# A change to a kernel

A Trainium2 kernel in Tile. Each change is traced through the code before it is run; then its result is given, and at the end why.

## The inputs

From the reference program:

~~~python
D_MODEL = 1024
BATCH = 1
SEQ = 1024
DEPTH = 2
DEC_BATCH = 1
DEC_SEQ = 512
PAST_LEN = 128
N_MIXERS = 2
HEAD_DIM = 64
E_MIX = D_MODEL
A_GROUPS = ((128, 1), (512, 4), (2048, 16))
N_GROUPS_A = len(A_GROUPS)
H_A = E_MIX // HEAD_DIM
BLK_A = 64
QKV_A = 3 * N_GROUPS_A * E_MIX
IN_A = QKV_A + E_MIX
H_B = E_MIX // HEAD_DIM
KV_B = 4
REP_B = H_B // KV_B
WIN_B = 128
BLK_B = 128
DQ_B = H_B * HEAD_DIM
DKV_B = KV_B * HEAD_DIM
IN_B = DQ_B + 2 * DKV_B + E_MIX
N_LAYERS_A = (DEPTH + 1) // 2
N_LAYERS_B = DEPTH // 2
DEEPNORM_ALPHA = (2.0 * DEPTH) ** 0.25
DEEPNORM_BETA = (8.0 * DEPTH) ** -0.25
LN_EPS = 1e-5
kernel_name = "hybrid_dilated_swa_gqa_encoder"
_drawn_inputs = setup_inputs
def setup_inputs(seed: int = 0) -> dict:
    key = jax.random.key(seed)
    ks = jax.random.split(key, 15)
    f32 = jnp.float32
    d_sc = D_MODEL ** -0.5
    e_sc = E_MIX ** -0.5
    return {
        "x_prompt": jax.random.normal(ks[0], (BATCH, SEQ, D_MODEL), f32),
        "x_sample": jax.random.normal(ks[1], (DEC_BATCH, DEC_SEQ, D_MODEL), f32),
        "c_prompt": jax.random.normal(ks[2], (BATCH, D_MODEL), f32),
        "c_sample": jax.random.normal(ks[3], (DEC_BATCH, D_MODEL), f32),
        "w_mod": jax.random.normal(ks[4], (DEPTH, D_MODEL, 3 * D_MODEL), f32) * (0.5 * d_sc),
        "b_mod": jax.random.normal(ks[5], (DEPTH, 3 * D_MODEL), f32) * 0.01,
        "ln_g": 1.0 + 0.02 * jax.random.normal(ks[6], (DEPTH, D_MODEL), f32),
        "ln_b": 0.02 * jax.random.normal(ks[7], (DEPTH, D_MODEL), f32),
        "w_in_a": jax.random.normal(ks[8], (N_LAYERS_A, D_MODEL, IN_A), f32) * d_sc,
        "w_out_a": jax.random.normal(ks[9], (N_LAYERS_A, E_MIX, D_MODEL), f32) * (e_sc * DEEPNORM_BETA),
        "w_in_b": jax.random.normal(ks[10], (N_LAYERS_B, D_MODEL, IN_B), f32) * d_sc,
        "w_out_b": jax.random.normal(ks[11], (N_LAYERS_B, E_MIX, D_MODEL), f32) * (e_sc * DEEPNORM_BETA),
        "sink_b": jax.random.normal(ks[12], (N_LAYERS_B, H_B), f32),
    }
def setup_inputs(seed=0):
    import zlib
    import numpy as np
    out = dict(_drawn_inputs(seed))
    spreads = {}
    factors = {'b_mod': 32.658, 'sink_b': 33.016}
    for name, (base, spread) in spreads.items():
        noise = np.random.default_rng([zlib.crc32(name.encode()), seed]).standard_normal(out[name].shape)
        drawn = base * np.exp(spread * noise) if base else spread * noise
        out[name] = __import__('jax').numpy.asarray(drawn.astype(out[name].dtype))
    for name, factor in factors.items():
        out[name] = (out[name] * factor).astype(out[name].dtype)
    return out
~~~

## The kernel

This version passes the check below. Parts that the changes do not touch are left out, as marked.

~~~python
from collections import deque
from contextlib import ExitStack
import numpy as np
import concourse.bass as bass
import concourse.tile as tile
from concourse import mybir
from concourse._compat import with_exitstack
F32 = mybir.dt.float32
F32R = mybir.dt.float32r
AF = mybir.ActivationFunctionType
ALU = mybir.AluOpType
D = 1024
NK = D // 128
NP = 8
NH = 16
DH = 64
ALPHA = 4.0 ** 0.25
EPS = 1e-5
SLOTS = 6
NSLAB = 37
HUGE = 8e30
SLOPES = [float(np.float32(2.0 ** (-8.0 * i / NH))) for i in range(1, NH + 1)]
def patterns():
# ... lines 24 to 26 left out
    for S in (1024, 512):
# ... lines 28 to 30 left out
        for a in range(4 // nr):
            q = (rp >= nr * a) & (rp < nr * a + nr)
            rel = np.abs((rp + 4 * j)[None, :] - (rp + 4 * j)[q][:, None])
            out.append(fill(4.0 * rel, rel <= 64))
            rel = np.abs(j[q][None, :] - j[q][:, None])
            out.append(fill(16.0 * rel, (rp[q][None, :] == rp[q][:, None]) & (rel <= 64)))
    q = np.arange(128)[:, None]
    rel = np.abs(np.arange(256)[None, :] - 64 - q)
    out.append(fill(1.0 * rel, rel <= 64))
    rel = np.abs(np.arange(384)[None, :] - 128 - q)
    out.append(fill(1.0 * rel, rel <= 128))
    return np.ascontiguousarray(np.concatenate(out, axis=1))
P23 = {1024: 0, 512: 768}
PG1 = 1024
PB = 1280
NPAT = 1664
class Slabs:
# ... lines 48 to 50 left out
    def get(self, dtype=F32, shape=(128, 1024)):
        assert self.free, [t.name for _, t in self.of.values()]
        i = self.free.popleft()
        self.low = min(self.low, len(self.free))
        self.n += 1
        t = self.pool.tile(list(shape), dtype, tag=f"slab{i}", name=f"s{self.n}_{i}")
        self.of[id(t)] = (i, t)
        return t
    def put(self, *tiles):
        for t in tiles:
            i, _ = self.of.pop(id(t))
            self.free.append(i)
@with_exitstack
def trunk(ctx: ExitStack, tc: tile.TileContext, x_p, x_s, c_p, c_s, w_mod, b_mod, ln_g, ln_b,
          w_in_a, w_out_a, w_in_b, w_out_b, sink_b, pat_d, id_d, y_p, y_s):
    nc = tc.nc
    PSUM = bass.MemoryType.PSUM
    const = ctx.enter_context(tc.tile_pool(name="const", bufs=1))
    wk = ctx.enter_context(tc.tile_pool(name="wk", bufs=2))
    wp = ctx.enter_context(tc.tile_pool(name="wp", bufs=2))
    slab_pool = ctx.enter_context(tc.tile_pool(name="slabs", bufs=1))
    dram = ctx.enter_context(tc.tile_pool(name="scratch", bufs=1, space=bass.MemoryType.DRAM))
    pj = ctx.enter_context(tc.tile_pool(name="pj", bufs=2, space=PSUM))
    ps_s = ctx.enter_context(tc.tile_pool(name="ps_s", bufs=2, space=PSUM))
    ps_t = ctx.enter_context(tc.tile_pool(name="ps_t", bufs=2, space=PSUM))
    ps_o = ctx.enter_context(tc.tile_pool(name="ps_o", bufs=2, space=PSUM))
    slabs = Slabs(slab_pool, NSLAB)
    TOK = {"p": 1024, "s": 512}
    REQ = {"p": 0, "s": 1}
    x_in = {("p", 0): x_p[0], ("s", 0): x_s[0]}
    for r in "ps":
        x_in[r, 1] = dram.tile([TOK[r], D], F32, name=f"x1_{r}")
    y_out = {"p": y_p[0], "s": y_s[0]}
# ... lines 84 to 90 stand in the diff
    modT = [const.tile([128, 2, 24], F32, name=f"modT{l}") for l in range(2)]
    bT = [const.tile([128, 24], F32, name=f"bT{l}") for l in range(2)]
    delayed = []
    queues = []
    now = [0]
# ... lines 96 to 107 left out
    def after(n, f):
        delayed.append((now[0] + n, f))
    class Queue:
        def __init__(self, tasks, slots):
            self.left, self.n, self.slots, self.t, self.done = deque(tasks), len(tasks), slots, 0, 0
        def step(self):
            f = self.left.popleft()
            self.done += 1
            if f is not None:
                f()
    def spread(tasks, slots):
        q = Queue(tasks, slots)
        queues.append(q)
        return q
# ... lines 122 to 136 left out
    def load_c():
        rows = slabs.get()
        crow = rows[0:16, 0:128]
        nc.sync.dma_start(crow[0:8], c_p[0].rearrange("(k p) -> k p", p=128))
        nc.sync.dma_start(crow[8:16], c_s[0].rearrange("(k p) -> k p", p=128))
        return rows
    def make_sc(rows):
        crow, th = rows[0:16, 0:128], rows[0:16, 128:256]
        nc.scalar.activation(th, crow, AF.Tanh, scale=0.5)
        nc.vector.scalar_tensor_tensor(th, th, 1.0, crow, ALU.add, ALU.mult)
        nc.vector.tensor_scalar(th, th, 0.5, None, ALU.mult)
        t = ps_t.tile([128, 512], F32, tag="t", name="t")
        nc.tensor.transpose(t[:, 0:16], th, ident[0:16, 0:16])
        nc.vector.memset(sc, 0.0)
        nc.vector.tensor_copy(sc[:, :, 0:2].rearrange("p k r -> p r k"),
                              t[:, 0:16].rearrange("p (r k) -> p r k", r=2))
    def load_b(l, rows):
        brow = rows[0:24, 256 + 128 * l:384 + 128 * l]
        nc.sync.dma_start(brow, b_mod[l].rearrange("(k p) -> k p", p=128))
        return brow
    def make_b(l, brow):
# ... lines 158 to 170 stand in the diff
            for par in range(2):
                for c in range(2):
                    g = 2 * c + par
                    k = 2 * i + par
                    nc.tensor.matmul(a[32 * g:32 * g + 32, :], lhsT=sc[:, k, :],
                                     rhs=ts[k][:, c * 512:(c + 1) * 512],
                                     start=(i == 0), stop=(i == NK // 2 - 1),
                                     tile_position=(0, 32 * g))
        slabs.put(*ts)
        m = wk.tile([128, 512], F32, tag="stg", name="modrow")
        nc.scalar.activation(m, a, AF.Copy)
        return m
    def mod_tr(l, third, m):
        t = ps_t.tile([128, 4, 128], F32, tag="t", name="t")
        for cb in range(4):
            nc.tensor.transpose(t[:, cb, :], m[:, cb * 128:(cb + 1) * 128], ident)
        u = wk.tile([128, 4, 128], F32, tag="stg", name="modcol")
        nc.scalar.activation(u, t, AF.Copy)
        v = u.rearrange("p b (c q r) -> p q r c b", c=2, q=2)
        bb = bT[l][:, third * 8:third * 8 + 8].rearrange("p (c b) -> p c b", c=2)
        for r in range(2):
            o = modT[l][:, r, third * 8:third * 8 + 8]
            oo = o.rearrange("p (c b) -> p c b", c=2)
            nc.vector.tensor_tensor(oo, v[:, 0, r], v[:, 1, r], ALU.add)
            nc.vector.tensor_tensor(oo, oo, bb, ALU.add)
            if third == 1:
                nc.vector.tensor_scalar(o, o, 1.0, None, ALU.add)
    U = {}
    def u_alloc(r, l, h):
        for k in range(NK):
            U[r, l, h, k] = slabs.get(F32R, (128, 2, 512))
    def u_free(r, l, h=None):
        for q in range(TOK[r] // 512) if h is None else [h]:
            for k in range(NK):
                slabs.put(U.pop((r, l, q, k)))
    def u_make(r, l, h, k, xs, b0=0):
        n = len(xs)
        t = ps_t.tile([128, 4, 128], F32, tag="t", name="t")
        for b in range(n):
            nc.tensor.transpose(t[:, b, :], xs[b][:, k * 128:(k + 1) * 128], ident)
        s = wk.tile([128, 512], F32, tag="stg", name="ustg")[:, :128 * n]
        m = modT[l][:, REQ[r], :]
        nc.scalar.activation(s, t[:, :n].rearrange("p b t -> p (b t)"), AF.Identity,
                             bias=m[:, k:k + 1], scale=m[:, 8 + k:9 + k])
        u = U[r, l, h, k][:, :, 128 * b0:128 * (b0 + n)]
        nc.vector.tensor_copy(u[:, 0], s)
        nc.vector.tensor_tensor(u[:, 1], s, u[:, 0].bitcast(F32), ALU.subtract)
    def load_x(r, l, h, b0=0, n=4):
        xs = []
        for b in range(b0, b0 + n):
            t = slabs.get()
            o = h * 512 + b * 128
            nc.sync.dma_start(t, x_in[r, l][o:o + 128, :])
            xs.append(t)
        return xs
    plan = []
    def chunk(src, groups, pre=None, post=None, lo=nc.gpsimd):
        plan.append([src, groups, pre, post, lo])
    raw_t, w_t = {}, {}
    def w_load(i):
        if i < len(plan):
            t = wp.tile([128, NK, 128], F32, tag="raw", name="raw", bufs=2)
            nc.sync.dma_start(t, plan[i][0].rearrange("(k p) c -> p k c", p=128))
            raw_t[i] = t
    def w_split(i):
        if i < len(plan):
            t = raw_t.pop(i)
            hi = wp.tile([128, NK, 128], F32R, tag="hi", name="hi")
            lo = wp.tile([128, NK, 128], F32R, tag="lo", name="lo")
            nc.scalar.activation(hi, t, AF.Copy)
            plan[i][4].tensor_tensor(lo, t, hi.bitcast(F32), ALU.subtract)
            w_t[i] = (hi, lo)
    def run_plan():
        for i, (src, groups, pre, post, _) in enumerate(plan):
            if pre:
                pre()
            w_load(i + 2)
            hi, lo = w_t.pop(i)
            for gi, (rhs, evac) in enumerate(groups):
                a = pj.tile([128, 512], F32, tag="a", name="a")
                n = 0
                for k in range(NK):
                    for w, part in ((hi, 0), (hi, 1), (lo, 0)):
                        nc.tensor.matmul(a, lhsT=w[:, k, :], rhs=rhs(k, part),
                                         start=(n == 0), stop=(n == 3 * NK - 1))
                        n += 1
                        if n % 4 == 0 and n < 3 * NK:
                            slot()
                            if gi == 0 and n == 8:
                                w_split(i + 1)
                evac(a)
                slot()
            if post:
                post()
    def u_rhs(r, l, h):
        return lambda k, part: U[r, l, h, k][:, part]
    class Step:
# ... lines 268 to 279 stand in the diff
            s.P.append(p)
        nc.vector.tensor_scalar(nm, s.st[:, s.b, :, 0], -1.0, None, ALU.mult)
        for h in range(2):
            p = s.P[h]
            nc.scalar.activation(p[:, :s.n], p[:, :s.n], AF.Exp, bias=nm[:, h:h + 1],
                                 accum_out=s.st[:, s.b, h, 1:2])
    def att_b(s):
        s.PT = []
        for h in range(2):
            t = ps_t.tile([128, 4, 128], F32, tag="t", name="t")
            pt = wk.tile([128, 3, 128], F32, tag="PT", name="PT", bufs=4)
            for i, (c0, n, r0, _) in enumerate(s.keys):
                nc.tensor.transpose(t[0:r0 + n, i, :], s.P[h][:, c0 - r0:c0 + n], ident)
            i = 0
            while i < len(s.keys):
                _, n, r0, _ = s.keys[i]
                j = i + 1
                while n == 128 and j < len(s.keys) and s.keys[j][1] == 128:
                    j += 1
                if h == 0:
                    nc.scalar.activation(pt[r0:r0 + n, i:j], t[r0:r0 + n, i:j], AF.Copy)
                else:
                    nc.vector.tensor_copy(pt[r0:r0 + n, i:j], t[r0:r0 + n, i:j])
                i = j
            s.PT.append(pt)
    def att_c(s):
        o = ps_o.tile([128, 128], F32, tag="o", name="o")
        last = len(s.keys) - 1
        for i, (_, n, r0, v) in enumerate(s.keys):
            for h in range(2):
# ... lines 310 to 328 stand in the diff
        return t
    class Pack:
        def __init__(self, S, names, dtype):
            per = 1024 // S
            self.tiles = [slabs.get(dtype, (128, per, S)) for _ in range(-(-len(names) // per))]
# ... lines 334 to 336 left out
        def free(self):
            slabs.put(*self.tiles)
# ... lines 339 to 347 left out
    def stack_q(a, pk, S, h, permuted):
        for e in range(2):
# ... lines 350 to 352 left out
            nc.vector.tensor_tensor(w[64 - 64 * e:128 - 64 * e], src,
                                    w[64 * e:64 * e + 64].bitcast(F32), ALU.subtract)
    def stack_k(a, pk, S, h, permuted):
        wl, f = half_view(pk["KL"], S, h, permuted)
        for e in range(2):
# ... lines 358 to 361 left out
            nc.vector.tensor_tensor(wl[64 * e:64 * e + 64], src,
                                    w[64 * e:64 * e + 64].bitcast(F32), ALU.subtract)
# ... lines 364 to 375 left out
    def silu_z(a, dst, h):
        th = wk.tile([128, 512], F32, tag="stg", name="th")
        nc.scalar.activation(th, a, AF.Tanh, scale=0.5)
        nc.vector.scalar_tensor_tensor(dst[:, 512 * h:512 * h + 512], th, 1.0, a, ALU.add, ALU.mult)
    def v_chunks(vt, v, chunks, n):
        t = ps_t.tile([128, 4, 128], F32, tag="t", name="t")
        s0 = chunks[0][0]
        for s, r0, c0, m in chunks:
            nc.tensor.transpose(t[0:r0 + m, s - s0, :], vt[:, c0 - r0:c0 + m], ident)
        i = 0
        while i < len(chunks):
            s, r0, _, m = chunks[i]
# ... lines 388 to 391 left out
            copy(v[r0:r0 + m, s:e], t[r0:r0 + m, s - s0:e - s0])
            i = j
    def v_group(p, name, st, S, h, permuted):
        def evac(a):
            if h == 0:
                st["VT"] = slabs.get(F32, (128, 1024))
            plain(a, st["VT"][:, :S], S, h, permuted)
            if h == S // 512 - 1:
# ... lines 400 to 407 left out
                for i, c in enumerate(parts):
                    def f(c=c, last=(i == len(parts) - 1)):
                        v_chunks(vt, v, c, len(c))
                        if last:
                            slabs.put(vt)
                    after(3 + 2 * i, f)
        return evac
    def steps_23(p, r, st):
        S = TOK[r]
        nb = S // 128
        out = []
        for b in range(nb):
# ... lines 420 to 425 left out
            if S == 1024:
# ... lines 427 to 433 left out
                s.bias = lambda h, a=a: st["bias23"][h][:, 384 * a:384 * a + 384]
            else:
# ... lines 436 to 440 left out
                s.bias = lambda h: st["bias23"][h]
            s.scores = scores
            s.out = st["O23"][:, 128 * b:128 * b + 128]
            out.append(s)
        return out
    def steps_1(p, r, st):
        S = TOK[r]
# ... lines 448 to 452 left out
        for b in range(nb):
# ... lines 454 to 459 left out
            for i in (b, b + 1):
                if i == 0:
                    s.keys.append((c, 64, 0, vv(0)))
                    c += 64
                elif i == nb:
                    s.keys.append((c, 64, 64, vv(0)))
                    c += 64
                else:
                    s.keys.append((c, 128, 0, vv(i)))
                    c += 128
            off = k0 - (128 * b - 64)
            s.bias = lambda h, off=off, n=s.n: st["bias1"][h][:, off:off + n]
            s.scores = lambda h, t, b=b, k0=k0, n=s.n: stacked_scores(t, st["pk1"], h, 128 * b, k0, n)
            s.out = st["O1"][:, 128 * b:128 * b + 128]
            out.append(s)
        return out
    st_d = {r: [dram.tile([TOK[r], 4], F32, name=f"st_{r}{p}") for p in range(NP)] for r in "ps"}
    f_d = {(r, l): [dram.tile([(4 if l == 0 else 2) * TOK[r] // 128, 128], F32, name=f"f_{r}{l}_{p}")
                    for p in range(NP)] for r in "ps" for l in range(2)}
    def exchange(p, r, st):
        S = TOK[r]
# ... lines 481 to 488 left out
        st["st23n"] = wk.tile([128, nb, 2, 2], F32, tag="st23n", name="st23n")
        nc.sync.dma_start(st["st23n"].rearrange("q b h s -> q b (h s)"),
                          st_d[r][p].rearrange("(b q) s -> q b s", q=128))
    def merge_tasks(p, r, l, st):
        S = TOK[r]
        nb = S // 128
        nf = 2 if l == 0 else 1
        def m1():
            a = st["st1"]
            M = wk.tile([128, nb, 2], F32, tag="M", name="M", bufs=1)
            st["dd"] = wk.tile([128, 2, nb, 2], F32, tag="dd", name="dd", bufs=1)
# ... lines 500 to 504 left out
            nc.vector.tensor_tensor(st["dd"][:, 0], a[:, :, :, 0], M, ALU.subtract)
            nc.vector.tensor_tensor(st["dd"][:, 1], other, M, ALU.subtract)
            nc.scalar.activation(st["dd"], st["dd"], AF.Exp)
        def m2():
            dd = st["dd"]
            t = wk.tile([128, 2, nb, 2], F32, tag="tt", name="tt", bufs=1)
            nc.vector.tensor_tensor(t[:, 0], dd[:, 0], st["st1"][:, :, :, 1], ALU.mult)
            if l == 0:
                nc.vector.tensor_tensor(t[:, 1], dd[:, 1], st["st23n"][:, :, :, 1], ALU.mult)
                nc.vector.tensor_tensor(t[:, 0], t[:, 0], t[:, 1], ALU.add)
            else:
                nc.vector.tensor_tensor(t[:, 0], t[:, 0], dd[:, 1], ALU.add)
            nc.vector.reciprocal(t[:, 1], t[:, 0])
            f = wk.tile([128, nf, 2, nb], F32, tag="f", name="f", bufs=1)
            for i in range(nf):
                nc.vector.scalar_tensor_tensor(f[:, i].rearrange("p h b -> p b h"), dd[:, i], 0.5,
                                               t[:, 1], ALU.mult, ALU.mult)
            st["f"] = f
        def m3():
            n = nf * 2 * nb
            t = ps_t.tile([128, 512], F32, tag="t", name="t")
            nc.tensor.transpose(t[0:n, 0:128], st["f"].rearrange("p f h b -> p (f h b)"), ident)
            ft = wk.tile([32, 128], F32, tag="ft", name="ft", bufs=1)
            nc.scalar.activation(ft[0:n], t[0:n, 0:128], AF.Copy)
            fd = f_d[r, l][p]
            nc.sync.dma_start(fd, ft[0:n])
            st["F"] = Pack(S, ["F0", "F1"][:nf], F32)
            for i in range(nf):
                for h in range(2):
                    row = (i * 2 + h) * nb
                    nc.sync.dma_start(st["F"][f"F{i}"][64 * h:64 * h + 64],
                                      fd[row:row + nb, :].rearrange("b q -> (b q)").partition_broadcast(64))
        def m4():
            F = st["F"]
            if l == 0:
                nc.gpsimd.tensor_tensor(st["O1"], st["O1"], F["F0"], ALU.mult)
                nc.vector.tensor_tensor(nat(F["F1"]), perm(st["O23"], S), nat(F["F1"]), ALU.mult)
            else:
                nc.vector.tensor_tensor(st["O1"], st["O1"], F["F0"], ALU.mult)
        def m5():
            o = st["O1"]
            if l == 0:
                nc.vector.tensor_tensor(o, o, st["F"]["F1"], ALU.add)
            nc.vector.tensor_tensor(o, o, st["Z"], ALU.mult)
# ... lines 549 to 552 left out
    def layer_a(r, half=None, tail=()):
        S = TOK[r]
# ... lines 555 to 558 left out
        for p in range(NP):
# ... lines 560 to 563 left out
            def alloc23(st=st, p=p):
                if S == 1024:
                    st["pk4"] = Pack(S, ST, F32R)
                    st["pp"] = Pack(S, ["Q16", "K16", "V4", "V16"], F32)
                else:
                    st["pp"] = Pack(S, ["Q4", "K4", "Q16", "K16", "V4", "V16"], F32)
# ... lines 570 to 576 stand in the diff
                st["OZ"] = Pack(S, ["O23", "O1", "Z"], F32)
                for m in st["OZ"].a:
                    st[m] = st["OZ"][m]
# ... lines 580 to 586 stand in the diff
                exchange(p, r, st)
                if S == 1024:
                    st["pk4"].free()
                st["pp"].free()
                def free1():
                    st["pk1"].free()
                    st["p1"].free()
                tasks = [None] + pipeline(steps_1(p, r, st)) + [free1] + merge_tasks(p, r, 0, st)
                if p == NP - 1:
                    prev["q"] = spread(tasks + list(tail), 8 * SLOTS - 6 if tail else 6 * SLOTS - 2)
                else:
                    spread(tasks, 6 * SLOTS * len(halves) - 2)
# ... lines 599 to 622 left out
            for i, (kind, src) in enumerate(seq):
                chunk(src, [(u_rhs(r, 0, h), ev(kind, h)) for h in halves],
                      pre={0: alloc23, 6: begin1}.get(i), post={9: end1}.get(i))
        return prev
    def layer_b(r, half=None, tail=()):
        S = TOK[r]
# ... lines 629 to 632 left out
        last = {}
        def alloc_kv():
            kv["k"] = Pack(S, [f"{m}{g}" for g in range(4) for m in ("KK", "KL")], F32R)
            per = 1024 // S
            kv["vt"] = [slabs.get() for _ in range(2 // per)]
        def k_evac(c, h):
            def f(a):
                for e in range(2):
                    me = slice(64 * e, 64 * e + 64)
                    hi = kv["k"][f"KK{2 * c + e}"][:, 512 * h:512 * h + 512]
                    lo = kv["k"][f"KL{2 * c + e}"][:, 512 * h:512 * h + 512]
                    for q in (e, 1 - e):
                        rows = slice(64 * q, 64 * q + 64)
                        nc.scalar.activation(hi[rows], a[me], AF.Copy)
                        nc.vector.tensor_tensor(lo[rows], a[me], hi[me].bitcast(F32), ALU.subtract)
# ... lines 648 to 652 left out
        def v_evac(c, h):
            def f(a):
                vt = wk.tile([128, 512], F32, tag="stg", name="vstg")
                copy(vt, a)
                def tr():
                    t = ps_t.tile([128, 4, 128], F32, tag="t", name="t")
                    for b in range(4):
                        nc.tensor.transpose(t[:, b, :], vt[:, b * 128:(b + 1) * 128], ident)
                    tt = kv["vt"][c % len(kv["vt"])].rearrange("p (s c) -> p s c", c=128)
                    o = (c // len(kv["vt"])) * nb + 4 * h
                    copy(tt[:, o:o + 4], t)
                after(3, tr)
            return f
        for c in range(2):
            chunk(w[:, 1024 + c * 128:1152 + c * 128], [(u_rhs(r, 1, h), k_evac(c, h)) for h in halves],
                  pre=alloc_kv if c == 0 else None)
        for c in range(2):
            chunk(w[:, 1280 + c * 128:1408 + c * 128], [(u_rhs(r, 1, h), v_evac(c, h)) for h in halves])
        def steps(p, st):
            g = p // 2
            out = []
            for b in range(nb):
                s = Step()
                s.b, s.st = b, st["st1"]
                i0, i1 = max(b - 1, 0), min(b + 2, nb)
                s.n = 128 * (i1 - i0)
                def vv(i):
# ... lines 680 to 686 stand in the diff
                                     rhs=kv["k"][f"KK{g}"][:, k0:k0 + n], start=True, stop=False)
                    rr = slice(64 * h, 64 * h + 64)
                    nc.tensor.matmul(t[:, :n], lhsT=q[rr, 128 * b:128 * b + 128],
                                     rhs=kv["k"][f"KL{g}"][rr, k0:k0 + n], start=False, stop=True)
                s.scores = scores
                s.out = st["O1"][:, 128 * b:128 * b + 128]
                out.append(s)
            return out
        for p in range(NP):
            st = {}
            def alloc(st=st, p=p):
                st["q"] = Pack(S, ["Q0", "Q1"], F32R)
# ... lines 699 to 708 stand in the diff
                        kv["k"].free()
                        slabs.put(*kv["vt"])
                tasks = [None] + pipeline(steps(p, st)) + [done]
                m = merge_tasks(p, r, 1, st)
                n = 2 * SLOTS * len(halves)
                if p == NP - 1 and tail:
# ... lines 715 to 721 stand in the diff
            chunk(w[:, 1536 + p * 128:1664 + p * 128],
                  [(u_rhs(r, 1, h), (lambda a, h=h, st=st, p=p: (silu_z(a, st["Z"], h),
                                                                 half(p, h) if half else None))) for h in halves],
                  post=begin)
        return last
    def load_g(r, l, h, G):
        G["t"] = {}
        def f(i):
            def load():
                t = slabs.get(F32, (128, 2, 512))
                for e in range(2):
                    nc.sync.dma_start(t[:, e], g_d[r, l][2 * i + e][:, 512 * h:512 * h + 512])
                G["raw", i] = t
            def split():
                t = G.pop(("raw", i))
                hi = slabs.get(F32R, (128, 2, 512))
                lo = slabs.get(F32R, (128, 2, 512))
                nc.scalar.activation(hi, t, AF.Copy)
                nc.vector.tensor_tensor(lo, t, hi.bitcast(F32), ALU.subtract)
                G["t"][i] = (hi, lo)
# ... lines 742 to 749 stand in the diff
        nc.sync.dma_start(lnw["g"], ln_g[l].partition_broadcast(128))
        nc.sync.dma_start(lnw["b"], ln_b[l].partition_broadcast(128))
# ... lines 752 to 770 stand in the diff
        def fin(b):
            def f():
                t = X["x"][b]
                (V if b % 2 else P).tensor_tensor(t, t, lnw["b"], ALU.add)
                o = h * 512 + b * 128
                if l == 0:
                    nc.sync.dma_start(x_in[r, 1][o:o + 128, :], t)
                else:
# ... lines 779 to 785 stand in the diff
                tasks.append(lambda k=k: u_make(r, 1, h, k, X["x"]))
            tasks.append(lambda: slabs.put(*X["x"]))
        if tail:
            tasks.append(tail)
        return tasks
    def out_proj(r, l, h, G, X, pre=None, post=None):
        w = (w_out_a if l == 0 else w_out_b)[0]
        def evac(dch):
            def f(a):
                y = wk.tile([128, 512], F32, tag="stg", name="ystg")
                m = modT[l][:, REQ[r], :]
                nc.scalar.activation(y, a, AF.Copy, scale=m[:, 16 + dch:17 + dch])
                def tr():
                    t = ps_t.tile([128, 4, 128], F32, tag="t", name="t")
                    for b in range(4):
                        nc.tensor.transpose(t[:, b, :], y[:, b * 128:(b + 1) * 128], ident)
# ... lines 802 to 811 stand in the diff
            return G["t"][k // 2][part][:, k % 2]
        def end():
            for i in range(4):
# ... lines 815 to 821 stand in the diff
        for dch in range(NK):
# ... lines 823 to 851 stand in the diff
        def start_bg():
            nc.sync.dma_start(sinks, sink_b[0].partition_broadcast(128))
            spread([None] * 10 + bg_mod(0, 2) + bg_mod(1, 0) + bg_mod(1, 1) + bg_mod(1, 2)
                   + bg_u(0) + bg_u(1), 7 * 10 * SLOTS)
        def last_half(l, name):
            def f(p, h):
# ... lines 858 to 868 stand in the diff
                if name == f"s{l}":
# ... lines 870 to 877 stand in the diff
            r, h = name[0], int((name + "0")[2])
            def f():
                after(4, lambda: spread(ln_tasks(r, l, h, X[name], tail), slots))
            return f
# ... lines 882 to 892 stand in the diff
            plan[i][2] = lambda: (f(), old() if old else None)
# ... lines 894 to 899 stand in the diff
            for b in range(4):
# ... lines 901 to 920 stand in the diff
_INS = ["x_prompt", "x_sample", "c_prompt", "c_sample", "w_mod", "b_mod", "ln_g", "ln_b",
        "w_in_a", "w_out_a", "w_in_b", "w_out_b", "sink_b"]
_OUTS = [((1, 1024, 1024), "float32"), ((1, 512, 1024), "float32")]
def kernel(**inputs):
# ... lines 925 to 933 left out
    for name, a in host:
        arrays[f"in_{name}_dram"] = a
        args.append(nc.dram_tensor(f"in_{name}_dram", a.shape, _mybir.dt.from_np(a.dtype), kind="ExternalInput").ap())
    for i, (shape, dtype) in enumerate(_OUTS):
        dt = _mybir.dt.from_np(_np.dtype(dtype))
        args.append(nc.dram_tensor(f"out_{i}_dram", shape, dt, kind="ExternalOutput").ap())
# ... lines 940 to 943 left out
~~~

## The check

Each version is built for the chip and then run in the instruction-level simulator with its race detector on. The run must end, and the outputs must be finite and agree with the reference within bounds. A version can fail by a data race, a semaphore race, a deadlock, NaN or inf, wrong values, a read of memory that it has not written, or a refusal by the build. The simulator fills memory that was never written with NaN and refuses most reads of bytes that still belong to an earlier tile. Tile gives a tile its slot at its first write; tiles of one tag take their slots in the order in which the code first writes them, while other ready work may be reordered; a deadlock over slots is found when the kernel is built. The race detector takes semaphore waits and drains, with what follows from them, as order. Queue order serves between TensorE's matmuls and transposes, except in the row-tile case below; on another engine it does not order a compute instruction's write after an earlier compute instruction's read, whatever the distance. It also counts as data races, when nothing orders them, two engines on one PSUM bank and 32-partition quadrant, reads included; two matmuls from different row tiles of one tiling mode into one bank and quadrant; and two Pool instructions in which different Q7 cores both read or both write the same 16 partitions, the cores being counted from each operand's start partition. A wait on an engine's compute instruction covers its earlier compute instructions. Most reads of SBUF or PSUM bytes last written under another tensor's name are refused, padding included.

## Change 1, to the kernel above

~~~diff
--- before.py
+++ after.py
@@ -84,7 +84,7 @@
     g_d = {(r, l): [dram.tile([128, TOK[r]], F32, name=f"g_{r}{l}_{p}") for p in range(NP)]
            for r in "ps" for l in range(2)}
     ident = const.tile([128, 128], F32, name="ident")
-    pat = const.tile([128, NPAT], F32, name="pat")
+    pat = const.tile([128, 1024], F32, name="pat")
     mhalf = const.tile([128, 1], F32, name="mhalf")
     sinks = const.tile([128, NH], F32, name="sinks")
     sc = const.tile([128, NK, 32], F32, name="sc")
@@ -158,13 +158,10 @@
         t = ps_t.tile([128, 512], F32, tag="t", name="t")
         nc.tensor.transpose(t[:, 0:24], brow, ident[0:24, 0:24])
         nc.vector.tensor_copy(bT[l], t[:, 0:24])
-    def load_mod(l, third):
-        ts = []
-        for k in range(NK):
-            t = slabs.get()
-            nc.sync.dma_start(t, w_mod[l, k * 128:(k + 1) * 128, third * D:(third + 1) * D])
-            ts.append(t)
-        return ts
+    def load_mod(l, third, k):
+        t = slabs.get()
+        nc.sync.dma_start(t, w_mod[l, k * 128:(k + 1) * 128, third * D:(third + 1) * D])
+        return t
     def mod_mm(ts):
         a = ps_t.tile([128, 512], F32, tag="t", name="t")
         for i in range(NK // 2):
@@ -268,12 +265,12 @@
         pass
     def att_a(s):
         ss = []
-        nm = wk.tile([128, 2], F32, tag="nm", name="nm", bufs=3)
+        nm = wk.tile([128, 2], F32, tag="nm", name="nm", bufs=4)
         s.P = []
         for h in range(2):
             t = ps_s.tile([128, 384], F32, tag="s", name="s")
             s.scores(h, t)
-            p = wk.tile([128, 384], F32, tag="P", name="P", bufs=4)
+            p = wk.tile([128, 384], F32, tag="P", name="P", bufs=6)
             nc.vector.tensor_tensor_reduce(
                 out=p[:, :s.n], in0=t[:, :s.n], in1=s.bias(h), op0=ALU.add, op1=ALU.max,
                 scale=0.125, scalar=-3e38, accum_out=s.st[:, s.b, h, 0:1])
@@ -310,19 +307,21 @@
                 nc.tensor.matmul(o[64 * h:64 * h + 64, :], lhsT=v(h)[r0:r0 + n, :],
                                  rhs=s.PT[h][r0:r0 + n, i, :], start=(i == 0), stop=(i == last))
         copy(s.out, o)
-    def pipeline(steps):
+    def pipeline(steps, lag=2):
         tasks = []
         n = len(steps)
-        for i in range(n + 2):
+        for i in range(n + lag + 1):
             if i < n:
                 tasks.append(lambda s=steps[i]: att_a(s))
-            if 0 <= i - 1 < n:
-                tasks.append(lambda s=steps[i - 1]: att_b(s))
-            if 0 <= i - 2 < n:
-                tasks.append(lambda s=steps[i - 2]: att_c(s))
-            if i >= n:
+            if 0 <= i - lag < n:
+                tasks.append(lambda s=steps[i - lag]: att_b(s))
+            if 0 <= i - lag - 1 < n:
+                tasks.append(lambda s=steps[i - lag - 1]: att_c(s))
+            if i >= n + lag - 1:
                 tasks.append(None)
         return tasks
+    def load_pat(c0, n, o=0):
+        nc.sync.dma_start(pat[:, o:o + n], pat_d[:, c0:c0 + n])
     def bias_tile(h, c0, n, tag, bufs):
         t = wk.tile([128, n], F32, tag=tag, name=tag, bufs=bufs)
         nc.gpsimd.tensor_scalar(t, pat[:, c0:c0 + n], SLOPES[h], 1.0, ALU.mult, ALU.mult)
@@ -570,7 +569,9 @@
                 for m in st["pp"].a:
                     st[m] = st["pp"][m]
                 n = 768 if S == 1024 else 256
-                st["bias23"] = [bias_tile(2 * p + h, P23[S], n, "bias", 2) for h in range(2)]
+                if p == 0:
+                    load_pat(P23[S], n)
+                st["bias23"] = [bias_tile(2 * p + h, 0, n, "bias", 2) for h in range(2)]
                 st["st23"] = wk.tile([128, nb, 2, 2], F32, tag="st23", name="st23")
                 st["st1"] = wk.tile([128, nb, 2, 2], F32, tag="st1", name="st1", bufs=3)
             def begin1(st=st, p=p):
@@ -580,7 +581,9 @@
                 st["pk1"] = Pack(S, ST, F32R)
                 st["p1"] = Pack(S, ["V1"], F32)
                 st["V1"] = st["p1"]["V1"]
-                st["bias1"] = [bias_tile(2 * p + h, PG1, 256, "bias1", 2) for h in range(2)]
+                if p == 0 and r == "s":
+                    load_pat(PG1, 256, 768)
+                st["bias1"] = [bias_tile(2 * p + h, 768, 256, "bias1", 2) for h in range(2)]
                 st["q23"] = spread([None] + pipeline(steps_23(p, r, st)), 4 * SLOTS * len(halves) - 2)
             def end1(st=st, p=p):
                 flush(st["q23"])
@@ -680,7 +683,7 @@
                     return lambda h: v_at(i, g // 2)[:, 64 * (g % 2):64 * (g % 2) + 64]
                 s.keys = [(128 * (i - i0), 128, 0, vv(i)) for i in range(i0, i1)]
                 off = 128 * (i0 - (b - 1))
-                s.bias = lambda h, off=off, n=s.n: st["bias"][h][:, off:off + n]
+                s.bias = lambda h, off=off, n=s.n: st["bias"][:, h, off:off + n]
                 def scores(h, t, b=b, k0=128 * i0, n=s.n):
                     q = st["q"][f"Q{h}"]
                     nc.tensor.matmul(t[:, :n], lhsT=q[:, 128 * b:128 * b + 128],
@@ -699,10 +702,15 @@
                 st["OZ"] = Pack(S, ["O1", "Z"], F32)
                 st["O1"], st["Z"] = st["OZ"]["O1"], st["OZ"]["Z"]
                 st["st1"] = wk.tile([128, nb, 2, 2], F32, tag="st1", name="st1", bufs=3)
+                if p == 0 and r == "s":
+                    load_pat(PB, 384)
+                st["bias"] = wk.tile([128, 2, 384], F32, tag="bias", name="bias")
+                for h in range(2):
+                    nc.gpsimd.tensor_scalar(st["bias"][:, h], pat[:, 0:384], SLOPES[2 * p + h], 1.0,
+                                            ALU.mult, ALU.mult)
             def begin(st=st, p=p):
                 if "q" in last:
                     flush(last["q"])
-                st["bias"] = [bias_tile(2 * p + h, PB, 384, "bias", 2) for h in range(2)]
                 def done():
                     st["q"].free()
                     if p == NP - 1:
@@ -715,7 +723,7 @@
                     last["q"] = spread(tasks + m + list(tail), 8 * SLOTS - 6)
                 else:
                     last["q"] = spread(tasks, n - 1)
-                    last["m"] = spread([None] * n + m, n + len(m))
+                    last["m"] = spread([None] * n + m, int(n + len(m)))
             chunk(w[:, p * 128:p * 128 + 128],
                   [(u_rhs(r, 1, h), (lambda a, h=h, st=st: stack_q(a, st["q"], S, h, False))) for h in halves],
                   pre=alloc)
@@ -742,8 +750,7 @@
                 slabs.put(t)
             return load, split
         fs = [f(i) for i in range(4)]
-        early = [fs[0][0], fs[1][0], fs[0][1], fs[2][0], fs[1][1], fs[2][1]]
-        return early, [fs[3][0], None, None, fs[3][1]]
+        return [a for a, _ in fs], [b for _, b in fs]
     lnw = {}
     def load_ln(l):
         lnw["g"], lnw["b"] = slabs.get(), slabs.get()
@@ -752,19 +759,17 @@
     def free_ln():
         slabs.put(lnw["g"], lnw["b"])
     def ln_tasks(r, l, h, X, tail=None):
-        rstd = {}
         V, P = nc.vector, nc.gpsimd
-        def stat(b):
-            def f():
-                mv = wk.tile([128, 2], F32, tag="mv", name="mv", bufs=4)
-                V.bn_aggr(mv, X["s6"][:, b])
-                P.tensor_scalar(mv[:, 1:2], mv[:, 1:2], EPS, None, ALU.add)
-                P.tensor_tensor(mv[:, 1:2], mv[:, 1:2], mhalf, ALU.pow)
-                rstd[b] = mv
-            return f
+        rstd = X["rstd"]
         def norm(b):
             def f():
                 t, mv = X["x"][b], rstd[b]
+                if tail is None and l == 1 and h == TOK[r] // 512 - 1 and r == "p":
+                    nm = wk.tile([128, 1], F32, tag="nmr", name="nmr", bufs=4)
+                    V.tensor_scalar(nm, mv[:, 0:1], mv[:, 1:2], -1.0, ALU.mult, ALU.mult)
+                    nc.scalar.activation(t, t, AF.Identity, bias=nm, scale=mv[:, 1:2])
+                    V.tensor_tensor(t, t, lnw["g"], ALU.mult)
+                    return
                 V.tensor_scalar(t, t, mv[:, 0:1], mv[:, 1:2], ALU.subtract, ALU.mult)
                 (P if b % 2 else V).tensor_tensor(t, t, lnw["g"], ALU.mult)
             return f
@@ -779,7 +784,7 @@
                     nc.sync.dma_start(y_out[r][o:o + 128, :], t)
                     slabs.put(t)
             return f
-        tasks = [stat(0), stat(1), norm(0), stat(2), norm(1), fin(0), stat(3), norm(2), fin(1), norm(3), fin(2), fin(3)]
+        tasks = [norm(0), norm(1), fin(0), norm(2), fin(1), norm(3), fin(2), fin(3)]
         if l == 0:
             tasks += [None, None, lambda: u_alloc(r, 1, h)]
             for k in range(NK):
@@ -802,10 +807,11 @@
                     for b in range(4):
                         v = X["x"][b][:, dch * 128:dch * 128 + 128]
                         nc.vector.scalar_tensor_tensor(v, v, ALPHA, t[:, b, :], ALU.mult, ALU.add)
-                    if dch % 2:
-                        q = dch // 2
-                        for b in range(4):
+                        if dch % 2:
+                            q = dch // 2
                             nc.vector.bn_stats(X["s6"][:, b, q], X["x"][b][:, 256 * q:256 * q + 256])
+                        if dch == NK - 1:
+                            X["stat"](b)
                 after(3, tr)
             return f
         def rhs(k, part):
@@ -815,7 +821,14 @@
                 slabs.put(*G["t"][i])
             if post:
                 post()
+        def stat(b):
+            mv = wk.tile([128, 2], F32, tag="mv", name="mv", bufs=8)
+            nc.vector.bn_aggr(mv, X["s6"][:, b])
+            nc.gpsimd.tensor_scalar(mv[:, 1:2], mv[:, 1:2], EPS, None, ALU.add)
+            nc.gpsimd.tensor_tensor(mv[:, 1:2], mv[:, 1:2], mhalf, ALU.pow)
+            X["rstd"][b] = mv
         def begin():
+            X["stat"], X["rstd"] = stat, {}
             X["s6"] = wk.tile([128, 4, 4, 6], F32, tag="s6", name="s6")
             if pre:
                 pre()
@@ -823,29 +836,19 @@
             chunk(w[:, dch * 128:dch * 128 + 128], [(rhs, evac(dch))], pre=begin if dch == 0 else None,
                   post=end if dch == NK - 1 else None, lo=nc.vector)
     with tc.manual_schedule():
-        rows = load_c()
-        brow = [load_b(0, rows), load_b(1, rows)]
-        nc.sync.dma_start(ident, id_d)
-        xs = load_x("s", 0, 0)
-        mods = [load_mod(0, t) for t in (1, 0)]
-        nc.vector.memset(mhalf, -0.5)
-        make_sc(rows)
-        make_b(0, brow[0])
-        make_b(1, brow[1])
-        slabs.put(rows)
         names = ("s0", "p00", "p01", "s1", "p10", "p11")
         G = {k: {} for k in names}
         X = {k: {} for k in names}
         gl = {k: load_g(k[0], int(k[1]), int((k + "0")[2]), G[k]) for k in names}
         def bg_mod(l, third):
-            box = {}
-            return [lambda: box.update(t=load_mod(l, third)), None, None, None,
-                    lambda: box.update(m=mod_mm(box["t"])), lambda: mod_tr(l, third, box["m"])]
+            box = {"t": []}
+            return ([lambda k=k: box["t"].append(load_mod(l, third, k)) for k in range(NK)]
+                    + [None, lambda: box.update(m=mod_mm(box["t"])), lambda: mod_tr(l, third, box["m"])])
         def bg_u(h):
             box = {}
             tasks = [lambda: u_alloc("p", 0, h)]
             for b in (0, 2):
-                tasks += [lambda b=b: box.update(x=load_x("p", 0, h, b, 2)), None, None]
+                tasks += [lambda b=b: box.update(x=load_x("p", 0, h, b, 2)), None, None, None]
                 tasks += [lambda k=k, b=b: u_make("p", 0, h, k, box["x"], b) for k in range(NK)]
                 tasks.append(lambda: slabs.put(*box["x"]))
             return tasks
@@ -858,11 +861,18 @@
                 if p == NP - 1:
                     u_free("p", l, h)
                     if h == 0:
-                        spread(gl[name][0] + gl[name][1], SLOTS)
+                        load, split = gl[name]
+                        spread([load[0], load[1], split[0], load[2], split[1], load[3], split[2], split[3]], SLOTS)
             return f
+        def early(name):
+            load, split = gl[name]
+            return [load[0], load[1], None, split[0], load[2], split[1], None, split[2]]
+        def late(name):
+            load, split = gl[name]
+            return [load[3], None, None, split[3]]
         layer_a("s")
         n_s = len(plan)
-        layer_a("p", last_half(0, "s0"), gl["p00"][1])
+        layer_a("p", last_half(0, "s0"), late("p00"))
         def pre(l, name, nxt, prev, n, tail=None):
             r, h = name[0], int((name + "0")[2])
             def f():
@@ -870,8 +880,7 @@
                     load_ln(l)
                 X[name]["x"] = load_x(r, l, h)
                 if nxt:
-                    early, late = gl[nxt]
-                    tasks = early if name == f"s{l}" else early + late
+                    tasks = early(nxt) + ([] if name == f"s{l}" else late(nxt))
                     spread([None] * 4 + tasks + [None], 7 * SLOTS)
             return f
         def post(l, name, slots, tail=None):
@@ -882,11 +891,11 @@
         def outputs(l, slots):
             for name, nxt, n in zip((f"s{l}", f"p{l}0", f"p{l}1"), (f"p{l}0", f"p{l}1", None), slots):
                 out_proj(name[0], l, int((name + "0")[2]), G[name], X[name],
-                         pre=pre(l, name, nxt, None, n), post=post(l, name, n, free_ln if nxt is None else None))
+                         pre=pre(l, name, nxt, None, n), post=post(l, name, n, free_ln if nxt is None and l == 0 else None))
         outputs(0, (40, 40, 30))
         layer_b("s")
         n_b = len(plan)
-        layer_b("p", last_half(1, "s1"), gl["p10"][1])
+        layer_b("p", last_half(1, "s1"), late("p10"))
         outputs(1, (40, 40, 1))
         def hook(i, f):
             old = plan[i][2]
@@ -894,6 +903,19 @@
         hook(1, start_bg)
         hook(n_s, lambda: u_free("s", 0))
         hook(n_b, lambda: u_free("s", 1))
+        rows = load_c()
+        brow = [load_b(0, rows), load_b(1, rows)]
+        nc.sync.dma_start(ident, id_d)
+        xs = load_x("s", 0, 0)
+        mods = [load_mod(0, 1, k) for k in range(NK)] + [load_mod(0, 0, k) for k in range(NK // 2)]
+        w_load(0)
+        mods = [mods[:NK], mods[NK:] + [load_mod(0, 0, k) for k in range(NK // 2, NK)]]
+        w_load(1)
+        nc.vector.memset(mhalf, -0.5)
+        make_sc(rows)
+        make_b(0, brow[0])
+        make_b(1, brow[1])
+        slabs.put(rows)
         xT = [slabs.get(F32, (128, 2, 512)) for _ in range(4)]
         for k in range(NK):
             t = ps_t.tile([128, 4, 128], F32, tag="t", name="t")
@@ -901,20 +923,21 @@
                 nc.tensor.transpose(t[:, b, :], xs[b][:, k * 128:(k + 1) * 128], ident)
             copy(xT[k // 2][:, k % 2], t.rearrange("p b t -> p (b t)"))
         slabs.put(*xs)
-        for i in range(2):
-            w_load(i)
-        nc.sync.dma_start(pat, pat_d)
-        for third, ts in ((1, mods[0]), (0, mods[1])):
-            mod_tr(0, third, mod_mm(ts))
+        mod_tr(0, 1, mod_mm(mods[0]))
+        row = mod_mm(mods[1])
+        w_split(0)
+        mod_tr(0, 0, row)
         u_alloc("s", 0, 0)
-        w_split(0)
         m = modT[0][:, REQ["s"], :]
         for k in range(NK):
-            s = wk.tile([128, 512], F32, tag="stg", name="ustg")
-            nc.scalar.activation(s, xT[k // 2][:, k % 2], AF.Identity, bias=m[:, k:k + 1], scale=m[:, 8 + k:9 + k])
+            t = xT[k // 2][:, k % 2]
+            if k % 3 == 2:
+                nc.vector.tensor_scalar(t, t, m[:, 8 + k:9 + k], m[:, k:k + 1], ALU.mult, ALU.add)
+            else:
+                nc.scalar.activation(t, t, AF.Identity, bias=m[:, k:k + 1], scale=m[:, 8 + k:9 + k])
             u = U["s", 0, 0, k]
-            nc.vector.tensor_copy(u[:, 0], s)
-            (nc.gpsimd if k % 2 else nc.vector).tensor_tensor(u[:, 1], s, u[:, 0].bitcast(F32), ALU.subtract)
+            nc.vector.tensor_copy(u[:, 0], t)
+            (nc.gpsimd if k % 2 else nc.vector).tensor_tensor(u[:, 1], t, u[:, 0].bitcast(F32), ALU.subtract)
         slabs.put(*xT)
         run_plan()
         drain()
~~~

### Trace

1. Hunks in order.
- `pat`: 1664 columns become 1024.
- `load_mod` loads one k slab per call.
- `att_a`: `nm` bufs 3 to 4, `P` bufs 4 to 6.
- `pipeline` takes `lag=2`; new `load_pat` fills part of `pat`.
- `alloc23` and `begin1`: partial loads at columns 0 and 768; biases read there.
- Layer B: the bias is one [128,2,384] tile on tag "bias", made in `alloc` rather than `begin`; `int(...)` wraps an integer.
- `load_g` returns loads and splits; `early`, `late` and `last_half` reorder them.
- LN: `stat` moves into `tr`; `mv` bufs 4 to 8; new `nmr` tag; the last LN normalizes on ScalarE; `free_ln` is not run after p11.
- `bg_mod` and `bg_u` get longer task lists.
- Startup moves after plan building; `xT` is scaled in place.

2. `pat` contents. Who writes each column before its read? Layer A "s", p=0: `load_pat(768, 256)` fills 0:256 and `bias_tile(..., 0, 256)` reads 0:256. In `begin1`, `load_pat(PG1, 256, 768)` fills 768:1024, then `bias_tile(..., 768, 256)` reads it. Layer A "p", p=0: `load_pat(0, 768)` fills 0:768, leaving 768:1024 as PG1, which `bias1` still needs. Layer B "s", p=0: `load_pat(PB, 384)` fills 0:384; layer B "p" reads the same columns with nothing between that overwrites them. No read reaches column 1024. The reloads are traced writes to one tile, so the Pool reads before and after them are dependencies for which semaphores are generated. The contents hold.

3. `P` slots with lag 2. Trip i=0 runs att_a(0); i=1, att_a(1); i=2, att_a(2), then att_b(0); i=3, att_a(3), att_b(1), att_c(0). Before att_b(0) three steps hold 2 tiles each, so 6, equal to `bufs=6`. att_a(3) needs the slots of step 0, whose transposes were emitted in trip 2. For n=8 the last trip is i=10: `range(n + lag + 1)` is 11 trips, with att_c(7). PT: att_b(1) precedes att_c(0), so 2+2=4, equal to `bufs=4`. The None entries fall at i=9 and 10, two as before, so the length stays 3n+2. `nm` is used up inside att_a.

4. Can two pipelines interleave on these tags? One weight group gives slots at n=4,8,12,16,20 plus one after `evac`, 6 in all. steps_1 with its merge is spread over 36·halves-2 slots, and the next `begin1` comes 36·halves slots later. `flush(st["q23"])` ends the other one. No interleaving arises.

5. Layer B bias slots. `alloc(p)` first-writes the tile while p-1 may still be read. Two slots serve p-1 and p; the owner of the reused slot is p-2, whose queue `begin(p-1)` flushed by `flush(last["q"])`. Across "s" to "p", `last` is fresh: "p" p=0 reuses s p=6, flushed by s `begin(7)`; "p" p=1 reuses s p=7, whose 11-slot queue ends within the 4·2·6=48 slots of K and V chunks. The index `st["bias"][:, h, off:off + n]` fits, `off+n` being at most 384. No slot wait points forward.

6. LN statistics. Are `X["stat"]` and `X["rstd"]` set in time? `begin` is the pre of dch 0 and sets both. For dch 7, evac schedules `tr` at now+3; one slot later post schedules `spread(ln_tasks(...))` at now+5, and `rstd = X["rstd"]` is evaluated only then. bn_stats for q=3 follows the update of columns 768:1024 for that b, and the aggregate follows q=3. `mv` bufs 8 covers two halves of four.

7. Last LN. `nm = mean * rstd * -1`, then Identity with scale rstd and bias nm gives (x-mean)·rstd. `nmr` is written by VectorE before ScalarE reads it, both in SBUF. The branch applies only to p11. `lnw` is not returned afterwards, but nothing allocates after it.

8. Slabs. Startup: rows 1, xs 4, mods 16 = 21; after rows is put, xT makes 24 of 37. `last_half`: l0 1, l1 2, s0 3, l2 4, s1 5, l3 6, s2 7 (8 during), s3 8 (9 during); the old order also peaked at 9. `bg_*`: 10+33+54=97 tasks against 78 over the same 420 slots. The second U half starts near slot 303 rather than 285, and the final pair load near 364 rather than 355, so the crowded end is entered later. Mods accumulate one by one, never above the former 8.

9. G timing. `early` loads pairs 0 to 2 (p 0 to 5), all merged by then; `late` sits in the tail after merge p=7. Twelve tasks with five Nones fit 42 slots, and the next projection begins after 48.

10. Startup. `plan` is complete before `w_load(0)` and `w_load(1)`. `raw` has 2 slots; `w_load(2)` in chunk 0 reuses the one read by `w_split(0)`, already emitted. `row` and one `modcol` fill the two "stg" slots. modT third 1 and third 0 are both written before the xT loop. `tensor_scalar` with two fp32 [P,1] scalars is legal since both share a dtype, as the Trainium skill's VectorE page asks. In-place same-pattern updates do not partially overlap.

11. SBUF bytes per partition, printed tiles. Slabs 37·4096=151552; wp 6·4096=24576; const 512+4096+4+64+1024+384+192=6276. wk: stg 4096, P 9216, PT 6144, bias 6144, bias1 2048, st23 256, st1 384, st23n 256, M 64, dd 128, tt 128, f 128, ft 512, s6 768, nm 32, mv 64, nmr 16: 30384. Sum 212788. The Trainium skill's SBUF page gives 224-16 KiB, about 208 KiB, leaving next to nothing. If every small buffer is rounded to 32 bytes, nm becomes 128, mv 256, nmr 128 and mhalf 32, and the sum is 213216, over that. Growth is 568 raw or 800 rounded. How rounding applies per buffer, and the construction in the left-out lines, are not shown; this stays open.

12. Weighing. Values, slots, order and initialisation close. The riskiest new access is the partial reload of `pat`, closed by the `p == 0` loads preceding each bias read. The one live danger is a build refusal for space, decided by a few hundred bytes of rounding. The raw sum fits, so the forecast is a pass, with a space refusal as the alternative.

Verdict before the run: it passes the check (chance of passing: 66 in 100).

### Result

The version was refused by the build.

~~~text
ValueError: Not enough space for pool "slabs" with 148 kb per partition, max_allocated=0 in MemoryType.SB. There was 147.625 kb per partition left
  Pool allocated at kernel.py:71
  line 964, in kernel: trunk(tc, *args)
~~~

## Trying a fix

Step 11 names this fault: pool "slabs" needs 148 kb, 37 tiles of 4096 bytes, and 147.625 kb is left, so 384 bytes are missing. `P` with `bufs=6` set it off. Moving `stat` into `tr` made the second `s6` buffer, 384 bytes, needless; two `nmr` buffers add margin.

~~~diff
--- before.py
+++ after.py
@@ -766,5 +766,5 @@
                 t, mv = X["x"][b], rstd[b]
                 if tail is None and l == 1 and h == TOK[r] // 512 - 1 and r == "p":
-                    nm = wk.tile([128, 1], F32, tag="nmr", name="nmr", bufs=4)
+                    nm = wk.tile([128, 1], F32, tag="nmr", name="nmr", bufs=2)
                     V.tensor_scalar(nm, mv[:, 0:1], mv[:, 1:2], -1.0, ALU.mult, ALU.mult)
                     nc.scalar.activation(t, t, AF.Identity, bias=nm, scale=mv[:, 1:2])
@@ -830,5 +830,5 @@
         def begin():
             X["stat"], X["rstd"] = stat, {}
-            X["s6"] = wk.tile([128, 4, 4, 6], F32, tag="s6", name="s6")
+            X["s6"] = wk.tile([128, 4, 4, 6], F32, tag="s6", name="s6", bufs=1)
             if pre:
                 pre()
~~~

The patch frees 384 bytes from `s6` and 64 from `nmr` at 32-byte padding, 64 more than is missing. The last `bn_aggr` of one projection comes in the `tr` of dch 7, about three slots into the next chunk; the next `s6` is first written in the `tr` of dch 1, later. An `nmr` slot waits only for an earlier ScalarE read. A race or deadlock that the refusal hid remains the main risk, so a pass is likely, not certain. Chance of passing: 77 in 100.

The patched version passed the check.

The run confirms that the pools now fit and that single `s6` and two `nmr` slots neither race nor deadlock; the patched version was not run on a chip. The patch cures the overflow and keeps the whole change. The third and fourth `nmr` writes must follow the first and second ScalarE reads, and the first write of a new `s6` the last `bn_aggr`, which comes before it on VectorE anyway. The `nmr` hunk was not tested alone.

## Why change 1 failed

The rule that decides, which the message applies, is that all SBUF pools open at the same time must together fit one partition. Tiles are padded to 32 bytes there. `pat` gives back 2560 bytes; `P`, `nm`, `mv` and `nmr` take 3072, 32, 128 and 128, a net growth of 800. The earlier kernel was protected by about 416 spare bytes. The patch saves 448, leaving about 64.

On a chip. The build refuses this version, so no program exists and nothing reaches a chip.

The trace in hindsight. Step 11 computed the decisive figure, 213216 against about 208 KiB, then called rounding "not shown", and step 12 took the raw sum, 212788, as fitting. Padding to 32 bytes per partition counts `nm`, `mv`, `nmr` and `mhalf` as 128, 256, 128 and 32. The printed tiles alone are then over the usable size, about 208 KiB, on the Trainium skill's SBUF page. The reported shortage is 384 bytes.

Step 8 is also wrong in a count. `start_bg` spreads four `bg_mod` lists, not three: 10+44+54 = 108 tasks against 84 before. The second U half then begins near slot 315 instead of 295, and the final pair load comes near 369 instead of 360, so the step's direction stands.

To carry over. When a change adds buffers or a tag to pools that almost fill SBUF, sum every tile with its 32-byte padding per partition and let that padded sum decide, since many [128, 1] and [128, 2] buffers cost several times their raw size.
